# A change to a kernel

A Trainium2 kernel in raw Bass. Each change is traced through the code before it is run; then its result is given, and at the end why.

## The inputs

From the reference program:

~~~python
D_MODEL = 1024
BATCH = 1
SEQ = 256
DEPTH = 2
N_A_LAYERS = DEPTH // 2
N_B_LAYERS = DEPTH - N_A_LAYERS
D_FF = 4 * D_MODEL
NORM_EPS = 1e-6
NEG = -1e30
DIFF_HEAD_DIM = 64
DIFF_HEADS = D_MODEL // (2 * DIFF_HEAD_DIM)
Q_BLOCK = 128
REL_BUCKETS = 32
REL_MAX_DIST = 128
REL_HEADS = 2 * DIFF_HEADS
NSA_HEAD_DIM = 64
NSA_HEADS = D_MODEL // NSA_HEAD_DIM
NSA_KV_HEADS = 4
NSA_GROUP = NSA_HEADS // NSA_KV_HEADS
CMP_LEN = 32
CMP_STRIDE = 16
CMP_HIDDEN = 256
SLC_LEN = 64
SLC_TOPK = 16
SLC_FORCED_LOCAL = 2
FORCE_BONUS = 1e4
WINDOW = 512
NSA_Q_BLOCK = 32
NSA_IN_COLS = NSA_HEADS * NSA_HEAD_DIM + 3 * NSA_HEADS
KV_COLS = 6 * NSA_KV_HEADS * NSA_HEAD_DIM
N_MIXERS = 2
MLA_HEADS = 8
MLA_Q_RANK = 384
MLA_KV_RANK = 256
MLA_NOPE_DIM = 128
MLA_ROPE_DIM = 64
MLA_V_DIM = 128
ROPE_THETA = 10000.0
MOBA_HEADS = 8
MOBA_HEAD_DIM = D_MODEL // MOBA_HEADS
MOBA_BLOCK = 256
MOBA_TOP_K = 3
REL_MAX_DISTANCE = 1024
D_FF_2 = 4 * D_MODEL
RMS_EPS = 1e-6
N_MOBA_LAYERS = DEPTH // 2
def setup_inputs(seed=0):
    out = dict(first_inputs(seed))
    for name, value in second_inputs(seed + 1).items():
        if name != "x":
            out[name + "_2"] = value
    return out
def setup_inputs(seed=0):
    import zlib
    import numpy as np
    out = dict(_drawn_inputs(seed))
    spreads = {}
    factors = {'attn_norm': 4.466,
     'a_subln': 5.865,
     'kv_ada_b': 5.941,
     'kv_norm': 8.0,
     'cmp_pos': 4.32,
     'mla_q_a_norm_2': 8.0,
     'mla_q_nope_norm_2': 8.0,
     'mla_q_rope_norm_2': 8.0,
     'mla_k_nope_norm_2': 8.0,
     'mla_k_rope_norm_2': 8.0,
     'moba_q_norm_2': 8.0,
     'moba_k_norm_2': 8.0}
    for name, (base, spread) in spreads.items():
        noise = np.random.default_rng([zlib.crc32(name.encode()), seed]).standard_normal(out[name].shape)
        drawn = base * np.exp(spread * noise) if base else spread * noise
        out[name] = __import__('jax').numpy.asarray(drawn.astype(out[name].dtype))
    for name, factor in factors.items():
        out[name] = (out[name] * factor).astype(out[name].dtype)
    return out
~~~

## The kernel

This version passes the check below. Parts that the changes do not touch are left out, as marked.

~~~python
from contextlib import ExitStack
import math
import numpy as np
import concourse.bass as bass
from concourse import mybir
F32 = mybir.dt.float32
F32R = mybir.dt.float32r
I32 = mybir.dt.int32
F16 = mybir.dt.float16
BF16 = mybir.dt.bfloat16
ALU = mybir.AluOpType
ACT = mybir.ActivationFunctionType
AX = mybir.AxisListType.X
P = 128
# ... lines 15 to 48 left out
    col, at = {}, 0
# ... lines 50 to 62 left out
def weight_plan():
# ... lines 64 to 117 left out
    plan += [(("l_in", 0), ("l_in", 0, 0), KT, 384, tok(KT, 0, 384)), (("l_in", 1), ("l_in", 0, 384), KT, 320, tok(KT, 0, 320))]
    l_uq = [(("l_uq", c), ("l_uq", 0, c * 384), 3, 384, tok(3, 0, 384)) for c in range(4)]
    l_ukv, l_o = mat("l_ukv", 256, 2048, "tttt"), mat("l_o", D, D, "tt")
    for half in range(2):
# ... lines 122 to 131 left out
def build(nc, dram, out):
# ... lines 133 to 142 left out
    first_piece = {}
    for i, (key, _, _) in enumerate(pieces):
        first_piece.setdefault(key, i)
    with ExitStack() as ctx:
# ... lines 147 to 244 left out
        lk = xn[:, :, :].rearrange("p t (h c) -> p t h c", c=P)
# ... lines 246 to 272 left out
        def lk_nope(t, h):
            return lk[:, t, h, :]
# ... lines 275 to 291 left out
        ss_ready = sem("ss_ready")
# ... lines 293 to 301 left out
        piece_of = {}
        n_uses = [0]
        owed = [0] * BANKS
        def bank_take(pe, key, readers=1):
# ... lines 306 to 310 left out
            piece_of[key] = len(read_end) - 1
# ... lines 312 to 320 left out
        def keep_ahead(who, p, n=PIECES):
            while p >= 0 and next_split[who] < min(p + n, len(pieces)):
                split[who](next_split[who])
                next_split[who] += 1
        def bank_full(eng, key):
            if eng.engine in (mybir.EngineType.Activation, mybir.EngineType.DVE):
                keep_ahead("act" if eng.engine == mybir.EngineType.Activation else "dve", piece_of[key])
# ... lines 328 to 348 left out
        def _(pe):
# ... lines 350 to 357 left out
            def turn(name, t, src=xn, tiles=KT):
                for half in range(2):
                    key = (name, "turn", 2 * t + half)
                    b = bank_take(pe, key)
                    piece_of[key] = -1
# ... lines 363 to 421 left out
            def by_feature(key, src, n, name=None, ready=None):
                for g in range(n // T):
# ... lines 424 to 434 left out
                    piece_of[use] = p
            def by_pairs(key, src, ready=None):
# ... lines 437 to 451 left out
                for g in range(2):
                    piece_of[key + (g,)] = p
            def by_token(key, src, kt, readers=1, first_k=0, between=None, apart=False, step=None):
                uses_ = [key + ("tok", t) for t in range(TT)]
                banks = [bank_take(pe, use, readers) for use in uses_]
                p0 = len(read_end)
# ... lines 458 to 467 left out
                if apart or between:
                    for t in range(TT):
                        if t and between:
                            between()
                        piece_of[uses_[t]] = p0
# ... lines 473 to 483 left out
                while not end:
                    p = piece_wait()
                    for t in range(TT):
                        last, end = part(t, p)
                        if end:
                            piece_of[uses_[t]] = p
# ... lines 490 to 569 left out
            def late_rows(i, k0=0, k1=KT):
                key = late[i]
                b = bank_take(pe, ("late_rows", i)) if k0 == 0 else uses["late_rows", i][0]
                if i < 2:
                    piece_of["late_rows", i] = -1
# ... lines 575 to 671 left out
            def turn_opening(half):
                for t in range(TT):
                    if half == 0:
# ... lines 675 to 677 left out
                        piece_of[use] = -1
# ... lines 679 to 686 left out
            def token_piece(key, banks, src, end):
# ... lines 688 to 690 left out
                for t in range(TT):
# ... lines 692 to 695 left out
                    if end:
                        piece_of[key + ("tok", t)] = p - 3
# ... lines 698 to 726 left out
            def qk_piece(head, b, i):
# ... lines 728 to 733 left out
                piece_of["a_qk", head] = p
            def out_end(key, src, banks, name=None):
                for t in range(TT):
                    for c in range(2):
# ... lines 738 to 745 left out
                        piece_of[use] = -1
# ... lines 747 to 862 left out
            def q_part(j, i):
# ... lines 864 to 870 left out
                if i == 3:
                    piece_of["q", j // 2] = p
# ... lines 873 to 1108 left out
            def in_piece(j):
                if j == 0:
                    l_banks["in"] = token_banks(("l_in", 1))
# ... lines 1112 to 1114 left out
                for t in range(TT):
# ... lines 1116 to 1119 left out
                    if k1 == KT:
                        piece_of["l_in", 1, "tok", t] = p
                        if t == 0:
                            last.then_inc(filled[l_banks["in"][0]], 1)
                piece_over(last, ("l_in", 1, "tok", 1) if k1 == KT else None)
# ... lines 1125 to 1158 left out
                                               kpe_tok[:, t, :, :].rearrange("p i c -> p (i c)"), ident[:, :])
                last.then_inc(filled[b], 1)
            def up_q(c):
                by_token(("l_uq", c), h, 3, readers=2)
            def up_kv(c):
                by_token(("l_ukv", c), h, 2, readers=3, first_k=3)
            def mla_scores(u):
                for what in "qk":
                    bank_emptied(pe, ("l_turn", what, u // 2))
                bank_emptied(pe, ("qpe_turn", u // 4))
                bank_emptied(pe, "kpe_turn")
                rows = slice(64 * (u % 2), 64 * (u % 2) + 64)
                head_scores("mla", u, [(q_t[:, u, :], k_t[:, u, :]), (qpe_t[rows, u // 2, :], kpe_t[rows, :])])
            def mla_mix(u):
                for t in range(TT):
                    bank_emptied(pe, ("l_ukv", u // 2, "tok", t))
                head_mix("mla", u)
            by_token(("l_in", 0), h, KT, readers=2, apart=True, step=turn_second("l", 12))
            in_piece(0)
            in_piece(1)
            latent_turn("q")
            in_piece(2)
            pe.wait_ge(sem("latq_low"), 2)
            up_q(0)
            latent_turn("kv")
            up_q(1)
            pe.wait_ge(sem("latkv_low"), 2)
            up_kv(0)
            up_kv(1)
            kpe_turn()
# ... lines 1189 to 1196 stand in the diff
            mla_scores(1)
            l_turns("q", 1)
            head_turn("mla", 0)
            mla_scores(2)
            mla_mix(0)
            head_turn("mla", 1)
            l_turns("k", 1)
            mla_scores(3)
            mla_mix(1)
            head_turn("mla", 2)
            mla_mix(2)
            qpe_turns(1)
            lo_banks = {}
            for i in range(4):
                out_part(("l_o", 0), "mla_low", h, lo_banks, 0, i)
            head_turn("mla", 3)
            for u in range(4, 8):
                c, k0 = divmod(u - 3, 2)[::-1]
                mla_scores(u)
                for i in range(4):
                    out_part(("l_o", c), "mla_low", h, lo_banks, 2 * k0, i)
                    if i == 1:
                        mla_mix(u - 1)
                head_turn("mla", u)
            for i in range(2):
                out_part(("l_o", 1), "mla_low", h, lo_banks, 4, i)
            mla_mix(7)
            for i in range(2, 4):
                out_part(("l_o", 1), "mla_low", h, lo_banks, 4, i)
            pe.wait_ge(sem("mla_low"), 8)
            out_end("l_o", h, lo_banks, "m2")
            pe.wait_ge(sem("table_split"), 1)
            mlp("m2", beside=lookup, inside=turn_first("o", 16))
            def moba_turns(what, half):
                pe.wait_ge(sem(f"o{what}_normed"), half + 1)
# ... lines 1232 to 1237 stand in the diff
                            last = nc.tensor.transpose(bank[:, b, i * T + t * P:i * T + t * P + P],
                                                       src[:, t, j * P:(j + 1) * P], ident[:, :])
                    last.then_inc(filled[b], 1)
            qkv_banks = {}
            def moba_piece(n):
                c = O_ORDER[n // 4]
                if n % 4 == 0:
                    qkv_banks[c] = [bank_take(pe, ("o_qkv", c, "tok", t), 2 if c < 4 else 1) for t in range(TT)]
                token_piece(("o_qkv", c), qkv_banks[c], h, n % 4 == 3)
            def moba_scores(u):
                for what in "qk":
                    bank_emptied(pe, ("o_turn", what, u // 2))
                head_scores("moba", u, [(q_t[:, u, :], k_t[:, u, :])])
            def moba_mix(u):
                for t in range(TT):
                    bank_emptied(pe, ("o_qkv", 4 + u // 4, "tok", t))
                head_mix("moba", u)
            by_token(("o_qkv", 0), h, KT, readers=2, apart=True, step=turn_second("o", 16))
            for n in range(4, 10):
                moba_piece(n)
            moba_turns("q", 0)
            for n in range(10, 12):
                moba_piece(n)
            moba_turns("k", 0)
            for u in range(4):
                moba_scores(u)
                moba_piece(12 + 3 * u)
                if u:
                    moba_mix(u - 1)
                moba_piece(13 + 3 * u)
# ... lines 1268 to 1296 left out
        rstd_at = {}
        @block.vector
        def _(dve):
# ... lines 1300 to 1370 left out
            def rstd(width, n, tag=None, eps=None):
                k = len(rstd_calls)
                rstd_calls.append((width, n, eps))
                if tag:
                    rstd_at[tag] = k
                return (k % 4) * 16
# ... lines 1377 to 1436 left out
            def diagonal(name, t):
                at = rstd(1, D, (name, t), "halves")
# ... lines 1439 to 1519 left out
            def final(t):
                at = rstd(1, D, ("final", t))
# ... lines 1522 to 1524 left out
            def last_of(key):
                return first_piece[key] + 3
            def ahead(*keys):
                for key in keys:
                    for p in range(first_piece[key], first_piece[key] + len(chunk_of[key][4])):
                        keep_ahead("dve", p)
            def mlp(tag, ada=(), other=None, last=None):
                ada = list(ada)
                base = first_piece[(f"{tag}_w1", 0)]
# ... lines 1534 to 1540 left out
                for j in range(64):
# ... lines 1542 to 1545 left out
                    if key[0].endswith("w1") and p == first_piece[key] + 3:
# ... lines 1547 to 1666 left out
            for t in range(TT):
                at = rstd(1, D, ("a0", t))
# ... lines 1669 to 1753 left out
            def diff_even(u):
                at = rstd(2, P, ("diff", u))
# ... lines 1756 to 1815 left out
            scaled_out("m0", "a_out", first_piece[("a_out_end", 1)], (h_hi, h_lo, gs, mod[:, 24:32]), 2)
# ... lines 1817 to 1859 left out
            keep_ahead("dve", first_piece[("w_kv", 1)])
            for t in range(TT):
                scaled_even("kv", t, b_out_h, 1)
                keep_ahead("dve", first_piece[("w_kv", 1)] + t)
# ... lines 1864 to 1877 left out
            keep_ahead("dve", first_piece[("w_kv", 2)] + 1)
# ... lines 1879 to 1970 left out
            p0 = first_piece[("b_in_end", 1)]
            for b in range(18):
# ... lines 1973 to 1980 left out
                if b % 2 and (b < 4 or b >= 8):
                    keep_ahead("dve", p0 + (b // 2 if b < 4 else b // 2 - 2))
# ... lines 1983 to 1992 left out
            keep_ahead("dve", first_piece[("b_out_mid", 1)])
            scaled_out("m1", "b_out", first_piece[("b_out_end", 1)], (h_hi, h_lo, gs, mod[:, 64 + 24:64 + 32]), 5)
# ... lines 1995 to 2029 left out
                for k in range(TT):
                    lo, n = (0, T) if k == 0 else (T, P)
                    link(v.tensor_scalar(dist[:, lo:lo + n], pos_f[:, 0, T - n:T], pos_f[:, 0, T + k:T + k + 1], 4096.0,
                                         ALU.subtract, ALU.mult))
                    link(v.tensor_scalar(dist_lo[:, lo:lo + n], pos_f[:, 1, T - n:T], pos_f[:, 1, T + k:T + k + 1], None,
                                         ALU.subtract))
                settle()
                link(v.tensor_tensor(dist, dist, dist_lo, ALU.add))
                settle()
                v.tensor_scalar(dist_16, dist, 0.0, FAR, ALU.max, ALU.min).then_inc(sem("dist_ready"), 1)
            def bias_steps(j):
                if j % 8 == 2 and 0 <= j // 8 - 1 < LOOKUPS:
                    s = j // 8 - 1
                    dve.wait_ge(sem("dist_in"), 64 if s < 4 else 128)
                    link(v.tensor_scalar(nearest, spread[s], edges[:, 0:1], edges[:, 1:2], ALU.max, ALU.min))
                    settle()
                    v.tensor_tensor(onehot[s % 2], nearest, spread[s], ALU.is_equal).then_inc(
                        sem("onehot_ready"), 1)
                    dve.wait_ge(sem("onehot_ready"), s + 1)
                if j % 8 == 5 and 0 <= j // 8 - 2 < LOOKUPS:
                    s = j // 8 - 2
                    src = bank_full(dve, ("bias2", s)).rearrange("p (m k h) -> p k h m", k=4, h=8)
                    to = bias2.rearrange("p h (k c) -> p k h c", k=4)[:, :, :, 16 * s:16 * s + 16]
                    block = mask[:, :].rearrange("p (k c) -> p k c", k=4)[:, :, 16 * s:16 * s + 16]
                    v.tensor_tensor(to, src, block.unsqueeze(2).to_broadcast([P, 4, 8, 16]), ALU.add).then_inc(
                        drained[uses[("bias2", s)][0]], 1)
            mlp("m1", ada_order[26:28], other=late_constants, last=lambda: (gate("m1"), gate_use("m1")))
            dve.wait_ge(sem("final_in"), 16)
            v.tensor_tensor(gl[:, :], params[:, col["an2_0"]:col["an2_0"] + KT], params[:, col["fn"]:col["fn"] + KT],
                            ALU.mult).then_inc(sem("gl_ready"), 1)
            dve.wait_ge(sem("gl_ready"), 1)
# ... lines 2061 to 2066 stand in the diff
                link(v.tensor_scalar(lazy_eps["l"][:, t:t + 1], ss[:, 16 * k:16 * k + 1], EPS / D, EPS * EPS, ALU.mult,
                                     ALU.add))
            link(v.tensor_scalar(x_sums["l"], x_sums["l"], 1.0 / D, EPS, ALU.mult, ALU.add))
            settle()
            v.tensor_tensor(lazy_eps["l"], lazy_eps["l"], x_sums["l"], ALU.mult).then_inc(sem("l_eps"), 1)
            def head_max(name, u, table):
                dve.wait_ge(sem(f"{name}_scored"), u + 1)
                if u >= 2:
                    dve.wait_ge(sem(f"{name}_exped"), 2 * u - 2)
                for t in range(TT):
                    lo, hi = (0, P) if t == 0 else (P, STRIP)
                    v.tensor_tensor_reduce(sc[:, u % 2, lo:hi], ps_s[:, u % 2, lo:hi], table[:, lo:hi], -1.0, 3e38,
                                           ALU.add, ALU.min, nmax[:, u, t:t + 1]).then_inc(sem(f"{name}_maxed"), 1)
            def head_weigh(name, u):
                dve.wait_ge(sem(f"{name}_exped"), 2 * u + 2)
                link(v.reciprocal(rinv[:, u, :], rsum[:, u, :]))
                settle()
                for t in range(TT):
                    lo, hi = (0, P) if t == 0 else (P, STRIP)
                    e_ = ex[:, u % ATT, lo:hi]
                    v.tensor_scalar(e_, e_, rinv[:, u, t:t + 1], None, ALU.mult).then_inc(sem(f"{name}_weights"), 1)
            def head_low(name, u, hi, lo):
                dve.wait_ge(sem(f"{name}_high"), u + 1)
                v.tensor_tensor(lo[:, u, :], ps_p[:, 1, 0:T], hi[:, u, :].bitcast(F32), ALU.subtract).then_inc(
                    sem(f"{name}_low"), 1)
            lat_gain = params[:, col["qan"]:col["qan"] + 5]
            p0 = first_piece[("l_in", 0)]
            def latent_low(what):
                first, n = (0, 3) if what == "q" else (3, 2)
                for t in range(TT):
                    dve.wait_ge(sem(f"lat{what}_high"), t + 1)
# ... lines 2098 to 2113 left out
                link(v.tensor_tensor(swap[..., 0:32], src[..., 32:64], table(1, 0, 32), ALU.mult))
                link(v.tensor_tensor(swap[..., 32:64], src[..., 0:32], table(1, 32, 64), ALU.mult))
                settle()
                return v.tensor_tensor(dst, dst, swap, ALU.add)
            def q_sums(half):
                for c in (2 * half, 2 * half + 1):
                    for t in range(TT):
                        bank_emptied(dve, ("l_uq", c, "tok", t))
                ats = []
                for lo, hi in ((0, P), (P, 192)):
                    ats.append(rstd(8, hi - lo, ("lq", lo, half)))
                    v.tensor_reduce(ss[:, ats[-1]:ats[-1] + 8].rearrange("p (t h) -> p t h", t=TT), l_sq["q"][:, :, :, lo:hi],
                                    AX, ALU.add).then_inc(ss_ready, 1)
                return ats, len(rstd_calls)
            def q_scale(half, sums):
                (at, _), n = sums
                dve.wait_ge(rstd_ready, n)
                for t in range(TT):
                    q_ = lq[:, t, 4 * half:4 * half + 4, 0:P]
                    ins = head_scale(q_, q_, at, t, 4, P)
                    if t == 0:
                        link(ins)
                ins.then_inc(sem("lq_normed"), 1)
            def q_rope(half, sums):
                (_, at), n = sums
                q_ = lq[:, :, 4 * half:4 * half + 4, P:192]
                for t in range(TT):
                    link(head_scale(q_[:, t], q_[:, t], at, t, 4, 64))
                settle()
                rope(qpe_tok[:, :, 4 * half:4 * half + 4, :], q_, 0, 4).then_inc(sem("qpe_ready"), 1)
            def k_sums(half):
# ... lines 2145 to 2151 stand in the diff
            def k_scale(half, sums):
                at, n = sums
                dve.wait_ge(rstd_ready, n)
                for t in range(TT):
                    k_ = lk[:, t, 4 * half:4 * half + 4, :]
                    ins = head_scale(k_, k_, at, t, 4, P)
                    if t == 0:
                        link(ins)
                ins.then_inc(sem("lk_normed"), 1)
            dve.wait_ge(sem("trig_ready"), 2)
            keep_ahead("dve", p0 + 3)
            at = rstd(TT, 384, "latq", "l")
            rstd_wait()
            for t in range(TT):
                key = ("l_in", 0, "tok", t)
                v.tensor_scalar(lat[:, t, 0:384], bank_full(dve, key)[:, 0:384], rs[:, at + t:at + t + 1], None,
                                ALU.mult).then_inc(drained[uses[key][0]], 1)
                bank_emptied(dve, key)
                v.memset(stat[:, 2:3], 0.0).then_inc(sem("latq_normed"), 1)
            cos, sin = trig[:, 0, :, :], trig[:, 1, :, :]
            for i, scale in enumerate(((P + 64) ** -0.5, 1.0)):
                for t in range(TT):
                    for lo in (0, 32):
                        link(v.scalar_tensor_tensor(rope_tab[:, 0, i, t, lo:lo + 32], pe_gain[:, i, lo:lo + 32], scale,
                                                    cos[:, t, :], ALU.mult, ALU.mult))
                        link(v.scalar_tensor_tensor(rope_tab[:, 1, i, t, lo:lo + 32], pe_gain[:, i, 32 - lo:64 - lo],
                                                    scale if lo else -scale, sin[:, t, :], ALU.mult, ALU.mult))
            settle()
            keep_ahead("dve", p0 + 5)
            latent_low("q")
            keep_ahead("dve", p0 + 6)
            at = rstd(TT, 256, "latkv", "l")
            at_p = rstd(TT, 64, "latpe", "l")
# ... lines 2185 to 2191 left out
            keep_ahead("dve", p0 + 8)
            latent_low("kv")
            link(rope(kpe_tok[:, :, 0, :], kpe_n[:, :, :], 1, 1))
            settle()
            v.tensor_copy(kpe_tok[:, :, 1, :], kpe_tok[:, :, 0, :]).then_inc(sem("kpe_ready"), 1)
            keep_ahead("dve", p0 + 10)
            q_half = q_sums(0)
            keep_ahead("dve", p0 + 11)
            q_scale(0, q_half)
            keep_ahead("dve", p0 + 12)
            q_rope(0, q_half)
            keep_ahead("dve", p0 + 13)
            k_half = k_sums(0)
            keep_ahead("dve", p0 + 14)
            k_scale(0, k_half)
            keep_ahead("dve", p0 + 16)
            q_half = q_sums(1)
            head_max("mla", 0, mask)
            q_scale(1, q_half)
            head_weigh("mla", 0)
            head_max("mla", 1, mask)
            k_half = k_sums(1)
            head_weigh("mla", 1)
            head_max("mla", 2, mask)
            k_scale(1, k_half)
            head_low("mla", 0, h_hi, h_lo)
            head_weigh("mla", 2)
            q_rope(1, q_half)
            head_max("mla", 3, mask)
            head_low("mla", 1, h_hi, h_lo)
            keep_ahead("dve", p0 + 17)
            head_weigh("mla", 3)
# ... lines 2224 to 2230 stand in the diff
            behind_out("m2", "l_o", first_piece[("l_o_end", 1)])
            distances()
            mlp("m2", other=bias_steps)
            bank_emptied(dve, ("bias2", LOOKUPS - 1))
            square_root_free("m2")
            behind_down("o", "m2", False, last_of(("m2_w2", 7)))
            ats = [rstd(1, D, ("o", t)) for t in range(TT)]
            rstd_wait()
            for t, at in enumerate(ats):
                link(v.tensor_copy(o_root[:, t:t + 1], rs[:, at:at + 1]))
                link(v.tensor_scalar(lazy_eps["o"][:, t:t + 1], ss[:, at:at + 1], EPS / D, EPS * EPS, ALU.mult, ALU.add))
            signal("o_eps")
            def moba_norm(what, half):
                src = xn if what == "q" else o_tok
                c = {"q": 0, "k": 2}[what] + half
                for t in range(TT):
                    bank_emptied(dve, ("o_qkv", c, "tok", t))
                at = rstd(8, P, None, "o")
                v.tensor_reduce(ss[:, at:at + 8].rearrange("p (t h) -> p t h", t=TT),
                                o_sq[what].rearrange("p t (h c) -> p t h c", c=P), AX, ALU.add).then_inc(ss_ready, 1)
                rstd_wait()
                for t in range(TT):
                    s_ = src[:, t, half * W:(half + 1) * W].rearrange("p (h c) -> p h c", c=P)
                    ins = head_scale(s_, s_, at, t, 4, P)
                    if t == 0:
                        link(ins)
                ins.then_inc(sem(f"o{what}_normed"), 1)
            p0 = first_piece[("o_qkv", 0)]
            keep_ahead("dve", p0 + 3)
# ... lines 2260 to 2269 stand in the diff
                    head_low("moba", u - 1, hk_hi, hk_lo)
                keep_ahead("dve", p0 + 14 + 3 * u)
                if u in (1, 2):
                    moba_norm("qk"[u - 1], 1)
            for u in range(4, 8):
                head_max("moba", u, bias2[:, u, :])
                keep_ahead("dve", p0 + 20 + u)
                head_weigh("moba", u)
                head_low("moba", u - 1, hk_hi, hk_lo)
            head_low("moba", 7, hk_hi, hk_lo)
            behind_out("m3", "o_o", first_piece[("o_o_end", 1)])
            mlp("m3")
            square_root_free("m3")
            for t in range(TT):
                for n in range(2):
                    y_residual("m3", False, t, n)
        @block.scalar
        def _(act):
            a = nc.scalar
            n_squares = [0]
            def row(v_, n):
                return v_.rearrange("(a n) -> a n", a=1)[0:1, 0:n].to_broadcast([P, n])
            a.dma_start(params[:, :], dram["params"]).then_inc(sem("param_in"), 16)
            for t in range(TT):
                a.dma_start(x_res[:, t, :], dram["x"][0, t * P:(t + 1) * P, :]).then_inc(sem("x_in"), 16)
            a.dma_start(ident[:, :], dram["ident"]).then_inc(sem("ident_in"), 16)
            act.wait_ge(sem("param_in"), 16)
            a.activation(c_tmp[:, :], c_raw, ACT.Exp, scale=-1.0).then_inc(sem("silu_exp"), 1)
            a.dma_start(lam_in[:, :, :].rearrange("p a b -> p (a b)"),
                        row(dram["a_lambda"].rearrange("l a b -> (l a b)"), 256)).then_inc(sem("lam_in"), 16)
            act.wait_ge(sem("x_in"), 32)
            for t in range(TT):
                k = rstd_at[("a0", t)]
                if k:
                    act.wait_ge(ss_ready, k)
                a.activation(xn[:, t, :], x_res[:, t, :], ACT.Square,
                             accum_out=ss[:, 16 * k:16 * k + 1]).then_inc(ss_ready, 1)
# ... lines 2307 to 2316 left out
            def x_squares(name, t, ready=None, after=None):
                k = rstd_at[(name, t)]
# ... lines 2319 to 2322 left out
                if k:
                    act.wait_ge(ss_ready, k)
                at = (k % 4) * 16
                a.activation(ps_s[:, :, :].rearrange("p a c -> p (a c)"), x_res[:, t, :], ACT.Square,
                             accum_out=ss[:, at:at + 1]).then_inc(ss_ready, 1)
# ... lines 2328 to 2333 left out
            def ahead(*keys):
                for key in keys:
                    for p in range(first_piece[key], first_piece[key] + len(chunk_of[key][4])):
# ... lines 2337 to 2360 left out
            def half_squares(name, t, n, junk):
                k = rstd_at[(name, t)]
                act.wait_ge(x_ready, 4 * FAST.index(name) + 2 * t + n + 1)
                if n == 0 and k:
                    act.wait_ge(ss_ready, k)
# ... lines 2366 to 2368 left out
                if n:
                    ins.then_inc(ss_ready, 1)
# ... lines 2371 to 2392 left out
            def last_of(key):
                return first_piece[key] + 3
# ... lines 2395 to 2432 left out
            def mlp(tag):
                for b in range(2 * FF // W):
# ... lines 2435 to 2441 left out
                    if c >= 2:
                        act.wait_ge(*read_end[first_piece[(f"{tag}_w2", c - 2)] + 3])
# ... lines 2444 to 2446 left out
                keep_ahead("act", first_piece[(f"{tag}_w2", 7)])
# ... lines 2448 to 2489 left out
            def diff_squares(u):
# ... lines 2491 to 2495 left out
                k = rstd_at[("diff", u)]
                act.wait_ge(ss_ready, k)
# ... lines 2498 to 2501 left out
                a.activation(o_square, o[:, P:T], ACT.Square, scale=rinv[:, 2 * u, 1:2],
                             accum_out=ss[:, at + 1:at + 2]).then_inc(ss_ready, 1)
# ... lines 2504 to 2538 left out
            last = first_piece[("a_out_end", 1)]
# ... lines 2540 to 2600 left out
            p0 = first_piece[("b_in_end", 1)]
            for b in range(18):
# ... lines 2603 to 2611 left out
                if b % 2 == 0 and (b < 4 or b >= 8):
                    keep_ahead("act", p0 + (b // 2 if b < 4 else b // 2 - 2))
# ... lines 2614 to 2621 left out
            last = first_piece[("b_out_end", 1)]
# ... lines 2623 to 2651 left out
                                       ACT.Identity, scale=gn[:, j:j + 1])
                ins.then_inc(sem("x_high"), 1)
            def behind_down(name, last):
                keep_ahead("act", last - 3)
                for half in range(2):
                    turned_high(name, 0, half)
                keep_ahead("act", last - 1)
                turned_high(name, 1, 0)
                keep_ahead("act", last)
                turned_high(name, 1, 1)
                keep_ahead("act", last + 1)
            def behind_out(name, last):
                keep_ahead("act", last - 2)
                for half in range(2):
                    turned_high(name, 0, half)
                turned_high(name, 1, 0)
                keep_ahead("act", last - 1)
                turned_high(name, 1, 1)
                keep_ahead("act", last + 1)
            def token_squares(name):
                for t in range(TT):
                    a.activation(att[:, 0:D], x_res[:, t, :], ACT.Square, accum_out=x_sums[name][:, t:t + 1]).then_inc(
                        sem("x_squared"), 1)
                    if t == 0:
                        act.wait_ge(sem("x_squared"), 2 * list(x_sums).index(name) + 1)
            def rooted_squares(name):
                for t in range(TT):
                    k = rstd_at[(name, t)]
                    act.wait_ge(ss_ready, k)
                    at = (k % 4) * 16
                    a.activation(att[:, 0:D], x_res[:, t, :], ACT.Square, accum_out=ss[:, at:at + 1]).then_inc(ss_ready, 1)
# ... lines 2683 to 2688 stand in the diff
            def head_exps(name, u):
                if u >= ATT:
                    act.wait_ge(sem(f"{name}_turned"), u - ATT + 1)
                for t in range(TT):
                    lo, hi = (0, P) if t == 0 else (P, STRIP)
                    act.wait_ge(sem(f"{name}_maxed"), 2 * u + t + 1)
                    a.activation(ex[:, u % ATT, lo:hi], sc[:, u % 2, lo:hi], ACT.Exp, scale=-1.0, bias=nmax[:, u, t:t + 1],
                                 accum_out=rsum[:, u, t:t + 1]).then_inc(sem(f"{name}_exped"), 1)
            def head_copy(name, u):
                act.wait_ge(sem(f"{name}_turned"), u + 1)
                if u >= 2:
                    act.wait_ge(sem(f"{name}_mixed"), u - 1)
                a.activation(pt[:, u % 2, :], ps_p[:, 0, 0:STRIP], ACT.Copy).then_inc(sem(f"{name}_copied"), 1)
            def head_high(name, u, hi):
                act.wait_ge(sem(f"{name}_mixed"), u + 1)
                a.activation(hi[:, u, :], ps_p[:, 1, 0:T], ACT.Copy).then_inc(sem(f"{name}_high"), 1)
            lat_gain = params[:, col["qan"]:col["qan"] + 5]
            p0 = first_piece[("l_in", 0)]
            def latent_high(what):
                first, n = (0, 3) if what == "q" else (3, 2)
                for t in range(TT):
                    src = bank_full(act, ("lat", what, t))
                    for i in range(n):
                        ins = a.activation(h_hi[:, first + i, t * P:(t + 1) * P], src[:, i * P:(i + 1) * P], ACT.Identity,
                                           scale=lat_gain[:, first + i:first + i + 1])
                    ins.then_inc(sem(f"lat{what}_high"), 1)
            def up_q(c):
                if c == 0:
                    act.wait_ge(ss_ready, rstd_at["latpe"] + 1)
                if c == 2:
                    act.wait_ge(ss_ready, rstd_at["lq", P, 0] + 1)
                for t in range(TT):
                    key = ("l_uq", c, "tok", t)
                    src = bank_full(act, key)[:, 0:384].rearrange("p (h c) -> p h c", c=192)
                    a.activation(lq[:, t, 2 * c:2 * c + 2, :], src, ACT.Copy).then_inc(drained[uses[key][0]], 1)
# ... lines 2724 to 2729 stand in the diff
                    b = uses[key][0]
                    a.activation(lk[:, t, 2 * c:2 * c + 2, :], src[:, :, 0:P], ACT.Copy).then_inc(drained[b], 1)
                    a.activation(l_sq["k"][:, t, 2 * (c % 2):2 * (c % 2) + 2, :], src[:, :, 0:P], ACT.Square).then_inc(
                        drained[b], 1)
                    a.activation(v_tok[:, t, :].rearrange("p (h c) -> p h c", c=P)[:, 2 * c:2 * c + 2, :],
                                 src[:, :, P:2 * P], ACT.Copy).then_inc(drained[b], 1)
            def l_turned(what, half):
                dst, gain_ = (0, stat[:, 10:11]) if what == "q" else (2048, params[:, col["knn"]:col["knn"] + 1])
                for g in range(2 * half, 2 * half + 2):
                    drain(("l_turn", what, g), arena[:, dst + 2 * g * T:dst + (2 * g + 2) * T], (0, W), gain_)
            def qpe_turned(half):
                drain(("qpe_turn", half), extra[:, 3072 + 2 * half * T:3072 + (2 * half + 2) * T], (0, W))
            a.activation(stat[:, 10:11], params[:, col["qnn"]:col["qnn"] + 1], ACT.Copy, scale=(P + 64) ** -0.5).then_inc(
                sem("qnn_ready"), 1)
            k = rstd_at["latq"]
            act.wait_ge(ss_ready, k)
            at = (k % 4) * 16
            for t in range(TT):
                key = ("l_in", 0, "tok", t)
                src = bank_full(act, key)[:, 0:384]
                ins = a.activation(l_sq["q"][:, t, 0:2, :], src.rearrange("p (h c) -> p h c", c=192), ACT.Square,
                                   accum_out=ss[:, at + t:at + t + 1])
                ins.then_inc(drained[uses[key][0]], 1)
            for t in range(TT):
                act.wait_ge(drained[uses["l_in", 0, "tok", t][0]], uses["l_in", 0, "tok", t][2] - 1)
            a.activation(stat[:, 11:12], params[:, 0:1], ACT.Copy).then_inc(ss_ready, 1)
            keep_ahead("act", p0 + 3)
            latent_high("q")
            for t in range(TT):
                drain(("l_in", 1, "tok", t), lat[:, t, 384:704], (0, 320))
            for t in range(TT):
                bank_emptied(act, ("l_in", 1, "tok", t))
            for tag, lo, hi in (("latkv", 384, 640), ("latpe", 640, 704)):
                k = rstd_at[tag]
                act.wait_ge(ss_ready, k)
                at = (k % 4) * 16
                for t in range(TT):
                    ins = a.activation(l_sq["q"][:, t, 0:2, :].rearrange("p h c -> p (h c)")[:, 0:hi - lo], lat[:, t, lo:hi],
                                       ACT.Square, accum_out=ss[:, at + t:at + t + 1])
                    if t == 0:
                        ins.then_inc(sem("lat_squared"), 1)
                act.wait_ge(sem("lat_squared"), 1 if lo == 384 else 2)
                ins.then_inc(ss_ready, 1)
            up_q(0)
            latent_high("kv")
            up_q(1)
            up_kv(0)
            up_kv(1)
            drain("kpe_turn", kpe_t, (0, T))
            up_q(2)
# ... lines 2780 to 2787 stand in the diff
            head_exps("mla", 1)
            l_turned("q", 1)
            head_copy("mla", 0)
            head_exps("mla", 2)
            head_high("mla", 0, h_hi)
            head_copy("mla", 1)
            l_turned("k", 1)
            head_high("mla", 1, h_hi)
            head_copy("mla", 2)
            head_high("mla", 2, h_hi)
            qpe_turned(1)
            keep_ahead("act", p0 + 17)
# ... lines 2800 to 2807 stand in the diff
            behind_out("m2", first_piece[("l_o_end", 1)])
            token_squares("m2")
            mlp("m2")
            behind_down("o", last_of(("m2_w2", 7)))
            rooted_squares("o")
            def moba_square(what, half):
                c = {"q": 0, "k": 2}[what] + half
                to = xn if what == "q" else o_tok
                for t in range(TT):
                    key = ("o_qkv", c, "tok", t)
                    src = bank_full(act, key)
                    a.activation(to[:, t, half * W:(half + 1) * W], src, ACT.Copy).then_inc(drained[uses[key][0]], 1)
                    a.activation(o_sq[what][:, t, :], src, ACT.Square).then_inc(drained[uses[key][0]], 1)
            def moba_turned(what, half):
                dst, gain_ = (0, stat[:, 9:10]) if what == "q" else (2048, params[:, col["mkn"]:col["mkn"] + 1])
                for g in range(2 * half, 2 * half + 2):
                    drain(("o_turn", what, g), arena[:, dst + 2 * g * T:dst + (2 * g + 2) * T], (0, W), gain_)
            def moba_values(half):
                for t in range(TT):
                    drain(("o_qkv", 4 + half, "tok", t), v_tok[:, t, half * W:(half + 1) * W], (0, W), o_root[:, t:t + 1])
            a.activation(stat[:, 9:10], params[:, col["mqn"]:col["mqn"] + 1], ACT.Copy, scale=P ** -0.5).then_inc(
                sem("mqn_ready"), 1)
            p0 = first_piece[("o_qkv", 0)]
            moba_square("q", 0)
            moba_square("k", 0)
            act.wait_ge(sem("mqn_ready"), 1)
            moba_turned("q", 0)
            act.wait_ge(sem("o_eps"), 1)
# ... lines 2836 to 2843 stand in the diff
                    head_high("moba", u - 1, hk_hi)
                keep_ahead("act", p0 + 13 + 3 * u)
                if u == 2:
                    moba_square("k", 1)
                if u >= 2:
                    moba_turned("qk"[u - 2], 1)
                head_copy("moba", u)
# ... lines 2851 to 2858 stand in the diff
            behind_out("m3", first_piece[("o_o_end", 1)])
            token_squares("m3")
            mlp("m3")
        @block.gpsimd
        def _(pool):
            g_ = nc.gpsimd
            g_.memset(mhalf[:, :], -0.5).then_inc(sem("mhalf_set"), 1)
            pool.wait_ge(sem("mhalf_set"), 1)
            done = [0]
            squared_before = {rstd_at[(name, 0)]: tag for name, tag in (("kv", "m0"), ("final", "m1"), ("o", "m2"))}
            def roots(k):
                width, n, eps = rstd_calls[k]
                at = (k % 4) * 16
                pool.wait_ge(ss_ready, k + 1)
                if eps == "halves":
                    g_.tensor_scalar(rs[:, at:at + 1], ss[:, at:at + 1], ss[:, at + 1:at + 2], D * EPS, ALU.add,
                                     ALU.add).then_inc(sem("mean_ready"), 1)
                elif eps:
                    pool.wait_ge(sem(f"{eps}_eps"), 1)
                    for t in range(TT):
                        part = slice(at + t * width // TT, at + (t + 1) * width // TT)
                        ins = g_.tensor_scalar(rs[:, part], ss[:, part], 1.0 / n, lazy_eps[eps][:, t:t + 1], ALU.mult,
                                               ALU.add)
                    ins.then_inc(sem("mean_ready"), 1)
                else:
                    g_.tensor_scalar(rs[:, at:at + width], ss[:, at:at + width], 1.0 / n, EPS, ALU.mult,
                                     ALU.add).then_inc(sem("mean_ready"), 1)
                pool.wait_ge(sem("mean_ready"), k + 1)
                g_.tensor_tensor(rs[:, at:at + width], rs[:, at:at + width], mhalf[:, 0:width],
                                 ALU.pow).then_inc(rstd_ready, 1)
            def chunk_load(n):
# ... lines 2890 to 2900 left out
            for k in range(len(rstd_calls)):
                if k in squared_before:
                    squares(squared_before[k])
                if k == rstd_at[("diff", 0)]:
# ... lines 2905 to 2908 left out
                if rstd_at[("diff", 0)] <= k < rstd_at[("diff", 6)]:
                    n = 12 + 2 * (k - rstd_at[("diff", 0)])
# ... lines 2911 to 2975 left out
def kernel(**inputs):
# ... lines 2977 to 2993 left out
    stack_two = {"l_in": dram["mla_w_in_2"][0], "l_uq": dram["mla_w_uq_2"][0], "l_ukv": dram["mla_w_ukv_2"][0],
# ... lines 2995 to 3005 left out
~~~

## The check

Each version is built for the chip and then run in the instruction-level simulator with its race detector on. The run must end, and the outputs must be finite and agree with the reference within bounds. A version can fail by a data race, a semaphore race, a deadlock, NaN or inf, wrong values, a read of memory that it has not written, or a refusal by the build. The simulator fills memory that was never written with NaN and refuses most reads of bytes that still belong to an earlier tile.

## Change 1, to the kernel above

~~~diff
--- before.py
+++ after.py
@@ -1189,8 +1189,8 @@
             up_q(2)
             l_turns("q", 0)
             up_q(3)
+            up_kv(2)
             l_turns("k", 0)
-            up_kv(2)
             qpe_turns(0)
             mla_scores(0)
             up_kv(3)
@@ -1232,6 +1232,7 @@
                 src = xn if what == "q" else o_tok
                 for g in range(2 * half, 2 * half + 2):
                     b = bank_take(pe, ("o_turn", what, g))
+                    piece_of["o_turn", what, g] = -1
                     for i in range(2):
                         for t in range(TT):
                             j = 2 * g + i
@@ -2061,6 +2062,7 @@
             behind_down("l", "m1", True, last_of(("m1_w2", 7)))
             for t in range(TT):
                 final(t)
+            keep_ahead("dve", first_piece[("l_in", 0)] + 2)
             dve.wait_ge(sem("x_squared"), 2)
             for t in range(TT):
                 k = rstd_at["final", t] % 4
@@ -2145,7 +2147,7 @@
                 for c in (2 * half, 2 * half + 1):
                     for t in range(TT):
                         bank_emptied(dve, ("l_ukv", c, "tok", t))
-                at = rstd(8, P)
+                at = rstd(8, P, ("lk", half))
                 v.tensor_reduce(ss[:, at:at + 8].rearrange("p (t h) -> p t h", t=TT), l_sq["k"], AX,
                                 ALU.add).then_inc(ss_ready, 1)
                 return at, len(rstd_calls)
@@ -2224,7 +2226,7 @@
             head_low("mla", 2, h_hi, h_lo)
             for u in range(4, 8):
                 head_max("mla", u, mask)
-                keep_ahead("dve", p0 + 16 + u)
+                keep_ahead("dve", p0 + 14 + u)
                 head_weigh("mla", u)
                 head_low("mla", u - 1, h_hi, h_lo)
             head_low("mla", 7, h_hi, h_lo)
@@ -2260,10 +2262,10 @@
             moba_norm("q", 0)
             keep_ahead("dve", p0 + 7)
             moba_norm("k", 0)
-            keep_ahead("dve", p0 + 11)
+            keep_ahead("dve", p0 + 9)
             for u in range(4):
                 head_max("moba", u, bias2[:, u, :])
-                keep_ahead("dve", p0 + 12 + 3 * u)
+                keep_ahead("dve", p0 + (12 + 3 * u if u else 10))
                 head_weigh("moba", u)
                 keep_ahead("dve", p0 + 13 + 3 * u)
                 if u:
@@ -2683,6 +2685,7 @@
             act.wait_ge(sem("gl_ready"), 1)
             behind_down("l", last_of(("m1_w2", 7)))
             rooted_squares("final")
+            keep_ahead("act", first_piece[("l_in", 0)] + 2)
             act.wait_ge(ss_ready, rstd_at["final", 1] + 1)
             act.wait_ge(sem("final_done"), 2)
             token_squares("l")
@@ -2724,6 +2727,8 @@
                     a.activation(l_sq["q"][:, t, 2 * (c % 2):2 * (c % 2) + 2, :], src, ACT.Square).then_inc(
                         drained[uses[key][0]], 1)
             def up_kv(c):
+                if c == 2:
+                    act.wait_ge(ss_ready, rstd_at["lk", 0] + 1)
                 for t in range(TT):
                     key = ("l_ukv", c, "tok", t)
                     src = bank_full(act, key).rearrange("p (h c) -> p h c", c=T)
@@ -2780,8 +2785,8 @@
             act.wait_ge(sem("qnn_ready"), 1)
             l_turned("q", 0)
             up_q(3)
+            up_kv(2)
             l_turned("k", 0)
-            up_kv(2)
             qpe_turned(0)
             head_exps("mla", 0)
             up_kv(3)
@@ -2800,8 +2805,8 @@
             head_exps("mla", 3)
             head_copy("mla", 3)
             for u in range(4, 8):
+                keep_ahead("act", p0 + 14 + u)
                 head_exps("mla", u)
-                keep_ahead("act", p0 + 16 + u)
                 head_high("mla", u - 1, h_hi)
                 head_copy("mla", u)
             head_high("mla", 7, h_hi)
@@ -2836,8 +2841,8 @@
             moba_values(0)
             moba_turned("k", 0)
             for u in range(4):
+                keep_ahead("act", p0 + (12 + 3 * u if u else 10))
                 head_exps("moba", u)
-                keep_ahead("act", p0 + 12 + 3 * u)
                 if u == 1:
                     moba_square("q", 1)
                 if u:
@@ -2851,8 +2856,8 @@
                 keep_ahead("act", p0 + 14 + 3 * u)
             moba_values(1)
             for u in range(4, 8):
+                keep_ahead("act", p0 + 20 + u)
                 head_exps("moba", u)
-                keep_ahead("act", p0 + 20 + u)
                 head_high("moba", u - 1, hk_hi)
                 head_copy("moba", u)
             head_high("moba", 7, hk_hi)
~~~

### Trace

1. The diff in order.
 - PE: `up_kv(2)` moves ahead of `l_turns("k", 0)`. This touches PSUM ring banks and the weight pieces of `l_ukv` 2.
 - PE: `piece_of["o_turn", what, g] = -1`, which turns off the splitting that `bank_full` does for these banks.
 - DVE: `keep_ahead` at `l_in`+2 after `final(t)`.
 - DVE: `k_sums` gives its `rstd` call the tag `("lk", half)`.
 - DVE, mla loop: `p0 + 16 + u` becomes `p0 + 14 + u`.
 - DVE, moba: 11 becomes 9, and 12 becomes 10 at u=0.
 - ACT: `keep_ahead` at `l_in`+2 after `rooted_squares("final")`.
 - ACT `up_kv`: a wait on `ss_ready` for c == 2.
 - ACT: `up_kv(2)` moves ahead of `l_turned("k", 0)`.
 - ACT: three loops run `keep_ahead` before `head_exps`, with new numbers in two of them.

2. `up_kv(2)` and the bytes of `l_sq["k"]`. With c=2, `2 * (c % 2)` is 0, so ACT writes slots 0:2, the same bytes as `up_kv(0)`. DVE reads them in `k_sums(0)`. Formerly `l_turned("k", 0)` stood before this write, and its bank was filled only after `lk_normed`, hence after the reduction. Is that order lost? The new line `act.wait_ge(ss_ready, rstd_at["lk", 0] + 1)` replaces it. The reduction in `k_sums` carries `.then_inc(ss_ready, 1)`, and an increment on the producing instruction fires at its completion.

3. Could another increment meet that wait? `q_sums(0)` makes two `rstd` calls, indices k and k+1, with two increments. `k_sums(0)` is k+2, so the wait is for k+3. The next increment is in `q_sums(1)`, later on the same DVE queue, which the Trainium skill calls strict FIFO. It also needs `l_uq` 2 and 3 emptied. The value k+3 therefore means that the `k_sums(0)` reduction is done. The DVE block is written before the scalar block, so `rstd_at["lk", 0]` exists when ACT looks it up. The pool loop looks up other tags only.

4. Other bytes of `up_kv(2)`: `lk[:, t, 4:6, :]` and `v_tok` heads 4 and 5. `k_scale(0)` and `l_turns("k", 0)` use heads 0 to 3 of `lk`, which are disjoint. `v_tok` heads 4 and 5 are first read by `mla_mix(4)`, behind `bank_emptied`.

5. Can the swap make a cycle? PE now runs `up_q(3)`, `up_kv(2)`, `l_turns("k", 0)`, and ACT drains in that order. ACT's wait needs `k_sums(0)`, which needs `l_ukv` 0 and 1 emptied, both earlier. DVE's next steps are `keep_ahead` p0+14, `k_scale(0)` and p0+16. They need pieces up to p0+15 read, and none of those belongs to `up_kv(2)` if `l_uq` takes two pieces per chunk (the old numbers p0+20 to p0+23 fit that count). The weight order is already q3, kv2. The ring takes two banks each way, so the swap leaves later banks where they were.

6. `l_in`+2 on both engines. `keep_ahead(p)` splits up to p+PIECES-1, whose slot should come from piece p-1; the body of the splitter is left out. So PE must have read `l_in` piece 1. With `apart=True` both token tiles go over the pieces, so this needs `h` for both tiles. `behind_down("l", ...)` comes before on ACT and on DVE, and ACT's ends with `keep_ahead("act", last + 1)`, which is piece p0. The old ACT code then entered `bank_full` for `("l_in", 0, ...)`, whose `piece_of` is p0, with pieces p0 to p0+3 all needed; that implies PIECES of at least 4. ACT has issued the final squares by then, so `final(t)` on DVE is not held. `token_squares("l")` comes later and PE does not need it for `l_in` 0. No cycle shows.

7. mla loop. With `l_uq` at two pieces, `l_o` begins at p0+19. PE uses 20, 21, 22, 23 at u=4..7, then 24 before `mla_mix(7)`, and the two end pieces are 25 and 26. At u=7 the engines now call `keep_ahead` p0+21 and later block in `head_high` and `head_low` for head 7, which need piece 24. 21+PIECES-1 reaches 24 with four slots, which step 6 supports. At u=4, p0+18 needs piece 17 read, long past. The earlier position on ACT waits only for pieces that PE finishes before the scores.

8. moba loops on ACT. At u=0, 10 needs piece 9, read before `moba_turns("q", 0)`. At u=1, 15 needs piece 14. Could PE need `head_exps` of head 1 for that? The old DVE order called `keep_ahead` p0+15 before `head_weigh("moba", 1)`, so piece 14 precedes `head_turn` 1, the only PE step that needs those exponentials. At u=5, p0+25 needs piece 24, and the same argument holds with `head_weigh("moba", 5)`. At u=4, piece 23 is past because `moba_values(1)` drains it.

9. `piece_of["o_turn", ...] = -1`. PE runs pieces 4 to 9, then `moba_turns("q", 0)`. On ACT, `moba_square("k", 0)` calls `keep_ahead` with p-3 = 4 (c=2 ends at piece 7 if it is second in `O_ORDER`). Next comes `moba_turned("q", 0)`, which formerly split as for piece 9 and now splits nothing. PE needs pieces 8 and 9 split by ACT first. ACT has 4+PIECES-1: 7 with four slots, a hang; 9 with six, which suffices. PIECES stands in a line left out. The printed lines prove at least four and no more, so this remains open.

10. The other turns: `moba_values(0)` splits from piece 8, reaching 11 or more, all that `moba_turns("k", 0)` needs. For the second halves, `keep_ahead` p0+13+3u stands before. On DVE, 7 then 9 cover pieces 8 to 11.

11. Weighing. The memory hazard of `up_kv(2)` is closed by the new `ss_ready` wait, and the reordering matches on PE and ACT. The only place where the change removes something needed is step 9; it hangs if the piece ring has fewer than six slots, and nothing printed fixes that. No certain fault is shown. The forecast is a pass, with a deadlock at `moba_turned("q", 0)` as the main risk. The riskiest new access is the early write of `l_sq["k"]`, closed by `rstd_at["lk", 0] + 1`.

Verdict before the run: it passes the check (chance of passing: 62 in 100).

### Result

The version deadlocked.

~~~text
DeadlockException: Deadlock detected!
simulate(): machine quiescent with 32 timeline(s) still parked — deadlock:
  core 0 I-12096: parked on SemWait { wait: SyncWait { sync_type: semaphore, id: 120, ant_name: Some("hi_ready"), wait_mode: sem_ge_imm, wait_value: Some(290), wait_reg: None }, receive_overhead_ns: 7 }
  core 0 I-14549: parked on SemWait { wait: SyncWait { sync_type: semaphore, id: 112, ant_name: Some("filled2"), wait_mode: sem_ge_imm, wait_value: Some(47), wait_reg: None }, receive_overhead_ns: 8 }
  core 0 I-15308: parked on SemWait { wait: SyncWait { sync_type: semaphore, id: 124, ant_name: Some("ss_ready"), wait_mode: sem_ge_imm, wait_value: Some(31), wait_reg: None }, receive_overhead_ns: 8 }
  core 0 I-16152: parked on SemWait { wait: SyncWait { sync_type: semaphore, id: 121, ant_name: Some("lo_ready"), wait_mode: sem_ge_imm, wait_value: Some(290), wait_reg: None }, receive_overhead_ns: 0 }
  core 0 I-7493: parked on SemWait { wait: SyncWait { sync_type: semaphore, id: 121, ant_name: Some("lo_ready"), wait_mode: sem_ge_imm, wait_value: Some(290), wait_reg: None }, receive_overhead_ns: 29 }
[cut]
~~~

## Trying a fix

Step 9 found it. `filled2` 47 fits ACT in `moba_turned("q", 0)`, `hi_ready` 290 DVE's following split, `lo_ready` 290 PE before `moba_turns("q", 0)`, and `ss_ready` 31 the roots behind `moba_norm("k", 0)`. These owners are likely, since the message names no engine and is cut.

~~~diff
--- before.py
+++ after.py
@@ -2837,4 +2837,5 @@
             moba_square("k", 0)
             act.wait_ge(sem("mqn_ready"), 1)
+            keep_ahead("act", p0 + 9)
             moba_turned("q", 0)
             act.wait_ge(sem("o_eps"), 1)
~~~

ACT again splits through piece `p0 + 9` before it waits for the turned bank, as `bank_full` did before the change, so PE can read pieces 8 and 9 and turn. The split ahead asks only for pieces up to 8 read, which PE does before the turn. `moba_turned("k", 0)` is then covered to piece 12 at least. A second deadlock in the later moba loops, hidden so far, is the remaining risk; their printed numbers fit. Chance of passing: 88 in 100.

The patched version passed the check.

The run confirms that `keep_ahead("act", p0 + 9)` before `moba_turned("q", 0)` removes the deadlock. The try's words "splits through piece `p0 + 9`" are too short: the call splits through p0+9+PIECES-1, which is p0+12 with four slots. The turn itself needs pieces up to p0+9. The value of PIECES, `O_ORDER` and the body of the splitter stand in lines left out, so the counts rest on them. The patch cures the fault and keeps every line of the change; it gives up only what -1 saved on this first q turn, where ACT splits ahead of the wait as before the change. The -1 on the other turns passed, with no run testing it alone. The patched version was not run on a chip. No other place needs mending.

## Why change 1 failed

The rule comes from the code: an engine must not wait on a bank whose filling needs a split still ahead on its own queue. Before the change the default value that `bank_take` gave `piece_of` protected the first q turn, because `bank_full` split ahead before it waited; with -1, `while p >= 0` splits nothing. A chip would hang too (not run): ACT's queue is strict FIFO on the Trainium skill's PSUM page, and no increment remains to come.

The trace in hindsight. Step 9 reached the exact place and the arithmetic ("7 with four slots, a hang"), then left it open, and step 11 turned an open hang into a pass.

The printed code proves at least four. `piece_of[key + ("tok", t)] = p - 3` makes `keep_ahead` end exactly at piece p with four slots. `behind_down` likewise starts from `keep_ahead("act", last - 3)`. Step 7 had already used 4 in "21+PIECES-1 reaches 24 with four slots". Four was the proven minimum and was enough there; step 9 hangs at that same minimum, so it should have weighed as a likely hang and not as an open point. Nothing printed supported six.

Step 10's account of the other turns stands: `moba_values(0)` from p0+8 reaches at least p0+11, and the patched version passes with -1 there and on both second halves. The moba sums in step 8 lie past the point where ACT stopped in the failing run; the patched version ran through them.

To carry over. When a change removes the work-ahead that an engine does before a wait, count the last piece it has already split against the last piece the filling engine needs first, using the same ring depth in every step.
